# A change to a kernel

A Trainium2 kernel in Tile. Each change is traced through the code before it is run; then its result is given, and at the end why.

## The inputs

From the reference program:

~~~python
D_MODEL = 1024
BATCH = 1
SEQ = 256
DEPTH = 4
N_MIXERS = 3
N_CONV_LAYERS = (DEPTH + 2) // 3
N_DIL_LAYERS = (DEPTH + 1) // 3
N_RWKV_LAYERS = DEPTH // 3
CONV_WIDTH = 31
DIL_GROUPS = ((128, 1), (512, 4), (2048, 16))
DIL_HEADS = 16
DIL_HEAD_DIM = D_MODEL // DIL_HEADS
REL_BUCKETS = 32
REL_MAX_DIST = 2048
RWKV_HEAD = 64
RWKV_HEADS = D_MODEL // RWKV_HEAD
DECAY_LORA = 64
ICLR_LORA = 64
GATE_LORA = 128
RWKV_GN_EPS = 64e-5
MEM_LEN = 256
XATTN_HEADS = 4
XATTN_HEAD_DIM = D_MODEL // XATTN_HEADS
D_FF = 4 * D_MODEL
DEEPNORM_ALPHA = (2 * DEPTH) ** 0.25
DEEPNORM_BETA = (8 * DEPTH) ** -0.25
LN_EPS = 1e-5
kernel_name = "hybrid_conv_dilattn_rwkv7_deepnorm"
F32 = jnp.float32
~~~

The reference program's inputs, by name, type and shape:

~~~text
x: float32 [1, 256, 1024]
mem: float32 [1, 256, 1024]
rel_bias: float32 [32, 16]
a_w_in: float32 [2, 1024, 2048]
a_b_in: float32 [2, 2048]
a_dw: float32 [2, 31, 1024]
a_dw_b: float32 [2, 1024]
a_ln_g: float32 [2, 1024]
a_ln_b: float32 [2, 1024]
a_w_out: float32 [2, 1024, 1024]
a_b_out: float32 [2, 1024]
b_w_qkv: float32 [1, 1024, 9216]
b_w_out: float32 [1, 1024, 1024]
c_mu: float32 [1, 6, 1024]
c_w_rkv: float32 [1, 3, 1024, 1024]
c_w0: float32 [1, 1024]
c_w1: float32 [1, 1024, 64]
c_w2: float32 [1, 64, 1024]
c_a0: float32 [1, 1024]
c_a1: float32 [1, 1024, 64]
c_a2: float32 [1, 64, 1024]
c_g1: float32 [1, 1024, 128]
c_g2: float32 [1, 128, 1024]
c_k_k: float32 [1, 1024]
c_k_a: float32 [1, 1024]
c_r_k: float32 [1, 16, 64]
c_lnx_g: float32 [1, 1024]
c_lnx_b: float32 [1, 1024]
c_w_out: float32 [1, 1024, 1024]
x_w_q: float32 [4, 1024, 1024]
x_w_kv: float32 [4, 1024, 2048]
x_w_out: float32 [4, 1024, 1024]
m_w1: float32 [4, 1024, 4096]
m_w2: float32 [4, 4096, 1024]
ln_g: float32 [4, 3, 1024]
ln_b: float32 [4, 3, 1024]
~~~

## The kernel

This version passes the check below. Parts that the changes do not touch are left out, as marked.

~~~python
import math
from contextlib import ExitStack
import numpy as np
import concourse.bass as bass
import concourse.tile as tile
from concourse import mybir
from concourse._compat import with_exitstack
F32 = mybir.dt.float32
F32R = mybir.dt.float32r
I32 = mybir.dt.int32
AF = mybir.ActivationFunctionType
OP = mybir.AluOpType
AX = mybir.AxisListType
PSUM = bass.MemoryType.PSUM
P = 128
D = 1024
S = 256
KC = D // P
NT = S // P
DEPTH = 4
CW = 31
TAPS_PE = ((0, 0, 0, 8), (0, 10, 14, 14))
TAPS_SB = ((0, 0, 0, 0), (0, 0, 1, 1))
XH = 4
XE = 256
DFF = 4096
ALPHA = (2 * DEPTH) ** 0.25
LN_EPS = 1e-5
DIL = ((128, 1), (512, 4), (2048, 16))
DH = 16
DE = D // DH
BUCKETS = 32
REL_MAX = 2048
TW = 384
BIG = 1e30
RN = 64
GN_EPS = 64e-5
C0 = math.exp(-0.5)
RATIO = 4
SKEW = 3
TAIL = 2
FU = 3
LOP = 0
HB = 5
def bcast(ap, n=P):
    return bass.AP(tensor=ap.tensor, offset=ap.offset, ap=[[0, n]] + [list(x) for x in ap.ap])
def turns(work):
    work = list(work)
    while work:
        for g in list(work):
            try:
                next(g)
            except StopIteration:
                work.remove(g)
            else:
                yield
def weave(main, side=None, ratio=1):
    n = 0
    for _ in main:
        n += 1
        if side is not None and n % ratio == 0:
            next(side, None)
    for _ in side or ():
        pass
class Trunk:
    def __init__(self, ctx, tc, t):
        self.tc, self.nc, self.t = tc, tc.nc, t
        pool = lambda name, bufs, **kw: ctx.enter_context(tc.tile_pool(name=name, bufs=bufs, **kw))
        self.cst = pool("cst", 1)
        self.wp = pool("wp", 9)
        self.sb = pool("sb", 1)
        self.sm = pool("sm", 3)
        self.ps = pool("ps", 1, space=PSUM)
        self.dr = pool("dr", 1, space=bass.MemoryType.DRAM)
        nc = self.nc
        self.lo_eng = nc.vector
        ident = self.cst.tile([P, P], F32, name="ident")
        nc.gpsimd.memset(ident, 0.0)
        nc.gpsimd.affine_select(out=ident, in_=ident, compare_op=OP.not_equal, fill=1.0, base=0,
                                pattern=[[-1, P]], channel_multiplier=1)
        self.ident = ident
        ones = self.cst.tile([P, P], F32, name="ones")
        nc.vector.memset(ones, 1.0)
        self.ones = ones
        onesr = self.cst.tile([1, P], F32R, name="onesr")
        nc.scalar.copy(out=onesr, in_=ones[:1, :])
        self.onesr = onesr
        self.x = [self.cst.tile([P, D], F32, name=f"x{i}") for i in range(NT)]
        self.n = 0
    def A(self):
        return self.ps.tile([P, 512], F32, name="psA", tag="A", bufs=4)
    def B(self):
        return self.ps.tile([P, 512], F32, name="psB", tag="B", bufs=2)
    def T(self):
        return self.ps.tile([P, 512], F32, name="psT", tag="T", bufs=2)
    def g2(self, dt=F32):
        return self.sb.tile([P, 512], dt, name="g2", tag="g2", bufs=9)
    def xt(self):
        h = self.sb.tile([P, KC, S], F32R, name="xth", tag="xth", bufs=2)
        l = self.sb.tile([P, KC, S], F32R, name="xtl", tag="xtl", bufs=2)
        return h, l
    def chunk(self, src, shape, rows=P):
        nc = self.nc
        f = self.wp.tile([P, 1024], F32, name="ws", bufs=3)
        h = self.wp.tile([P, 1024], F32R, name="wh")
        l = self.wp.tile([P, 1024], F32R, name="wl")
        view = lambda a: a if shape is None else a.rearrange("p (a b) -> p a b", a=shape[0])
        nc.sync.dma_start(view(f)[:rows], src)
        nc.scalar.copy(out=h[:rows], in_=f[:rows])
        self.n += 1
        eng = nc.gpsimd if LOP and self.n % LOP == 0 else self.lo_eng
        eng.tensor_tensor(l[:rows], f[:rows], h.bitcast(F32)[:rows], op=OP.subtract)
        return view(h), view(l)
    def rows(self, w, k):
        return self.chunk(w[k * P:(k + 1) * P, :], None)
    def colunit(self, w, c0):
        return [self.chunk(w[q * 512:(q + 1) * 512, c0:c0 + 256].rearrange("(k p) n -> p k n", p=P), (4, 256))
                for q in range(2)]
    def split(self, hi, lo, src):
        self.nc.scalar.copy(out=hi, in_=src)
        self.nc.vector.tensor_tensor(lo, src, hi.bitcast(F32), op=OP.subtract)
    def gemm_tok(self, xt, t, ws, ps, k0=0, first=True, last=True):
        nc = self.nc
        xh, xl = xt
        n = len(ws)
        every = tuple(range(len(ps)))
        steps = [(k, every) for k in range(n)]
        if last:
            steps = steps[:-TAIL] + [(k, (j,)) for j in every for k in range(n - TAIL, n)]
        for k, js in steps:
            hi, lo = ws[k]
            a, b = xh[:, k0 + k, t * P:(t + 1) * P], xl[:, k0 + k, t * P:(t + 1) * P]
            for i, (l, r) in enumerate(((a, hi), (a, lo), (b, hi))):
                for j in js:
                    nc.tensor.matmul(ps[j], l, r[:, j * 512:(j + 1) * 512],
                                     start=first and k == 0 and i == 0, stop=last and k == n - 1 and i == 2)
    def gemm_feat(self, xt, unit, ps, toks=slice(0, S)):
        nc = self.nc
        xh, xl = xt[0][:, :, toks], xt[1][:, :, toks]
        for c in range(2):
            for k in range(KC):
                hi, lo = unit[k // 4]
                a, b = hi[:, k % 4, c * P:(c + 1) * P], lo[:, k % 4, c * P:(c + 1) * P]
                for i, (l, r) in enumerate(((a, xh[:, k, :]), (a, xl[:, k, :]), (b, xh[:, k, :]))):
                    nc.tensor.matmul(ps[:, c * S + toks.start:c * S + toks.stop], l, r, start=k == 0 and i == 0,
                                     stop=k == KC - 1 and i == 2)
    def gemm_unit(self, xt, unit, ps):
        nc = self.nc
        xh, xl = xt
        for m in range(2):
            for k in range(KC):
                hi, lo = unit[k // 4]
                a, b = xh[:, k, m * P:(m + 1) * P], xl[:, k, m * P:(m + 1) * P]
                for i, (l, r) in enumerate(((a, hi), (a, lo), (b, hi))):
                    nc.tensor.matmul(ps[:, m * 256:(m + 1) * 256], l, r[:, k % 4, :],
                                     start=k == 0 and i == 0, stop=k == KC - 1 and i == 2)
    def first_units(self, xt, t, units):
# ... lines 158 to 160 left out
        for n, unit in enumerate(units):
# ... lines 162 to 164 left out
            for k in range(KC):
                hi, lo = unit[k // 4]
                a, b = xh[:, k, t * P:(t + 1) * P], xl[:, k, t * P:(t + 1) * P]
                for i, (l, r) in enumerate(((a, hi), (a, lo), (b, hi))):
                    nc.tensor.matmul(out[-1][:, o], l, r[:, k % 4, :], start=k == 0 and i == 0,
                                     stop=k == KC - 1 and i == 2)
        return out
    def transposes(self, src4):
        pt = self.T()
        for i, b in enumerate(src4):
            self.pe_last = self.nc.tensor.transpose(pt[:, i * P:(i + 1) * P], b, self.ident).ins
        return pt
    def to_xt(self, xt, src, t):
        xh, xl = xt
        for q in range(2):
            pt = self.transposes([src[:, (4 * q + i) * P:(4 * q + i + 1) * P] for i in range(4)])
            self.split(xh[:, 4 * q:4 * q + 4, t * P:(t + 1) * P], xl[:, 4 * q:4 * q + 4, t * P:(t + 1) * P],
                       pt.rearrange("p (a b) -> p a b", a=4))
    def rsqrt(self, out, var, eps, n, pool=None):
        v = self.nc.vector
        pool = pool or self.sm
        a = pool.tile([P, n], F32, name="rs_a", tag=f"rs_a{n}")
        i = pool.tile([P, n], I32, name="rs_i", tag=f"rs_i{n}")
        s = pool.tile([P, n], F32, name="rs_s", tag=f"rs_s{n}")
# ... lines 189 to 191 left out
        if n == 1:
            v.tensor_scalar(a, var, eps, -0.5, op0=OP.add, op1=OP.mult)
            for _ in range(3):
                v.tensor_scalar(s, out, out, a, op0=OP.mult, op1=OP.mult)
                v.tensor_scalar(out, s, 1.5, out, op0=OP.add, op1=OP.mult)
            return
        v.tensor_scalar(a, a, -0.5, None, op0=OP.mult)
        for _ in range(3):
# ... lines 200 to 202 left out
    def load_gb(self, layer, which):
        g = self.sb.tile([P, D], F32, name="lng", tag="lng", bufs=1)
        b = self.sb.tile([P, D], F32, name="lnb", tag="lnb", bufs=1)
        self.nc.sync.dma_start(g, bcast(self.t["ln_g"][layer, which]))
        self.nc.sync.dma_start(b, bcast(self.t["ln_b"][layer, which]))
        return g, b
    def norm(self, t, ps, gb, xt):
        nc, v, x = self.nc, self.nc.vector, self.x[t]
        g, b = gb
        st = self.sm.tile([P, 2, 6], F32, name="bnst", tag="bnst")
        mv = self.sm.tile([P, 2], F32, name="bnmv", tag="bnmv")
        rs = self.sm.tile([P, 1], F32, name="bnrs", tag="bnrs")
        for j in range(2):
            xs = x[:, j * 512:(j + 1) * 512]
            v.scalar_tensor_tensor(xs, xs, ALPHA, ps[j], op0=OP.mult, op1=OP.add)
            v.bn_stats(st[:, j, :], xs)
        v.bn_aggr(mv, st)
        self.rsqrt(rs, mv[:, 1:2], LN_EPS, 1)
        for j in range(2):
            xs = x[:, j * 512:(j + 1) * 512]
            v.scalar_tensor_tensor(xs, xs, mv[:, 0:1], g[:, j * 512:(j + 1) * 512], op0=OP.subtract, op1=OP.mult)
            v.scalar_tensor_tensor(xs, xs, rs, b[:, j * 512:(j + 1) * 512], op0=OP.mult, op1=OP.add)
        if xt is not None:
            self.to_xt(xt, x, t)
    def project(self, oxt, w, gb, xt, pre=None):
        ws = [self.rows(w, k) for k in range(KC)]
        for t in range(NT):
            ps = [self.A(), self.A()]
            if pre is not None:
                pre(ps)
            self.gemm_tok(oxt, t, ws, ps, first=pre is None)
            self.norm(t, ps, gb, xt)
    def mem_t(self, pool=None, spare=False):
        if spare:
            mt = (self.sb.tile([P, KC, S], F32R, name="mth", tag="kt", bufs=2),
                  self.sb.tile([P, KC, S], F32R, name="mtl", tag="vt", bufs=2))
        elif pool is None:
            mt = self.xt()
        else:
            mt = pool.tile([P, KC, S], F32R, name="mth"), pool.tile([P, KC, S], F32R, name="mtl")
        for m in range(NT):
            mm = self.sb.tile([P, D], F32, name="memrow", tag="lng", bufs=1)
            self.nc.sync.dma_start(mm, self.t["mem"][0, m * P:(m + 1) * P, :])
            self.to_xt(mt, mm, m)
        return mt
    def kv_alloc(self):
        kt = self.sb.tile([P, KC, S], F32, name="kt", tag="kt", bufs=2)
        vt = self.sb.tile([P, NT, D], F32, name="vt", tag="vt", bufs=2)
        return kt, vt
    def kv_unit(self, layer, kv, u, mt):
        kt, vt = kv
        unit = self.colunit(self.t["x_w_kv"][layer], u * 256)
        ps = self.B()
        if u < 4:
            self.gemm_feat(mt, unit, ps)
            self.nc.scalar.copy(out=kt[:, 2 * u:2 * u + 2, :], in_=ps.rearrange("p (a b) -> p a b", a=2))
        else:
            self.gemm_unit(mt, unit, ps)
            self.nc.scalar.copy(out=vt[:, :, (u - 4) * 256:(u - 3) * 256], in_=ps.rearrange("p (a b) -> p a b", a=2))
    def xattn(self, layer, kv, xt, xt_out):
        nc, v, t_ = self.nc, self.nc.vector, self.t
        kt, vt = kv
        gb = self.load_gb(layer, 1)
        sc = XE ** -0.5
        oxt = self.xt()
        v3 = lambda a: a.rearrange("p (a b) -> p a b", a=2)
        qs, pts = {}, {}
        def query(h, unit):
            ps = self.B()
            self.gemm_feat(xt, unit, ps)
            q = qs[h] = self.g2()
            nc.scalar.copy(out=q, in_=ps)
        def scores(h):
            q = v3(qs.pop(h))
            sp = self.A()
            for t in range(NT):
                for e in range(2):
                    nc.tensor.matmul(sp[:, t * S:(t + 1) * S], q[:, e, t * P:(t + 1) * P], kt[:, 2 * h + e, :],
                                     start=e == 0, stop=e == 1)
            mx = self.sm.tile([P, 2], F32, name="mx", tag="mx")
            den = self.sm.tile([P, 2], F32, name="den", tag="den")
            v.tensor_reduce(out=mx, in_=v3(sp), axis=AX.X, op=OP.max)
            v.tensor_scalar(mx, mx, -sc, None, op0=OP.mult)
            p_ = self.g2()
            for t in range(NT):
                o = slice(t * S, (t + 1) * S)
# ... lines 289 to 294 left out
        def values(h):
            p_ = pts.pop(h)
            pt = self.transposes([p_[:, (2 * t + m) * P:(2 * t + m + 1) * P] for m in range(NT) for t in range(NT)])
            pT = v3(self.g2())
            nc.scalar.copy(out=pT, in_=v3(pt))
            op = self.B()
            for c in range(2):
                for m in range(NT):
                    nc.tensor.matmul(op[:, c * S:(c + 1) * S], vt[:, m, (2 * h + c) * P:(2 * h + c + 1) * P],
                                     pT[:, m, :], start=m == 0, stop=m == 1)
            self.split(oxt[0][:, 2 * h:2 * h + 2, :], oxt[1][:, 2 * h:2 * h + 2, :], v3(op))
        w = t_["x_w_q"][layer]
        units = [self.colunit(w, h * 256) for h in range(FU)]
        for h in range(FU):
            qs[h] = self.g2()
        for t in range(NT):
            for i, ps in enumerate(self.first_units(xt, t, units)):
                n = min(2, FU - 2 * i)
                q = self.g2()
                nc.scalar.copy(out=q[:, :n * 256], in_=ps[:, :n * 256])
                pt = self.transposes([q[:, c * P:(c + 1) * P] for c in range(2 * n)])
                for h in range(n):
                    v.tensor_copy(v3(qs[2 * i + h])[:, :, t * P:(t + 1) * P], v3(pt[:, h * 256:(h + 1) * 256]))
        for h in range(FU, XH):
            query(h, self.colunit(w, h * 256))
        scores(0)
# ... lines 321 to 326 left out
        values(3)
        self.project(oxt, t_["x_w_out"][layer], gb, xt_out)
    def mlp(self, layer, xt, xt_out):
        nc, t_ = self.nc, self.t
        gb = self.load_gb(layer, 2)
        ctx = ExitStack()
        mp = ctx.enter_context(self.tc.tile_pool(name="mp", bufs=1))
        w1, w2 = t_["m_w1"][layer], t_["m_w2"][layer]
        NU = DFF // 256
        hs, ws = {}, {}
        def hidden(u):
            hs[u] = mp.tile([P, 2, S], F32R, name="hth", bufs=HB), mp.tile([P, 2, S], F32R, name="htl", bufs=HB)
            return hs[u]
        def up(u):
            ps = self.B()
            self.gemm_feat(xt, self.colunit(w1, u * 256), ps)
            r = self.g2()
            nc.scalar.activation(r, ps, AF.Relu)
            nc.scalar.activation(r, r, AF.Square)
            self.split(*hidden(u), r.rearrange("p (a b) -> p a b", a=2))
        def down(u, t):
            if u not in ws:
                ws[u] = [self.rows(w2, 2 * u + i) for i in range(2)]
            self.gemm_tok(hs[u], t, ws[u], acc[t], first=u == 0, last=u == NU - 1)
        units = [self.colunit(w1, u * 256) for u in range(FU)]
        h01 = [hidden(u) for u in range(FU)]
        for t in range(NT):
            for i, ps in enumerate(self.first_units(xt, t, units)):
                n = min(2, FU - 2 * i)
                r = self.g2()
                nc.scalar.activation(r[:, :n * 256], ps[:, :n * 256], AF.Relu)
                nc.scalar.activation(r[:, :n * 256], r[:, :n * 256], AF.Square)
                pt = self.transposes([r[:, c * P:(c + 1) * P] for c in range(2 * n)])
                for u in range(n):
                    self.split(*(a[:, :, t * P:(t + 1) * P] for a in h01[2 * i + u]),
                               pt[:, u * 256:(u + 1) * 256].rearrange("p (a b) -> p a b", a=2))
        acc = [[self.A(), self.A()] for _ in range(NT)]
        up(FU)
        for u in range(NU - SKEW):
            for t in range(NT):
                down(u, t)
            if u + FU + 1 < NU:
                up(u + FU + 1)
        for u in range(NU - SKEW + FU + 1, NU):
            up(u)
        for t in range(NT):
            for u in range(NU - SKEW, NU):
                down(u, t)
            self.norm(t, acc[t], gb, xt_out)
        ctx.close()
    def conv_cols(self, j, cp):
        nc, t_ = self.nc, self.t
        cols = cp.tile([P, 3, P], F32, name="ccols", tag="ccols", bufs=1)
        pt = self.T()
        dw = t_["a_dw"][j].rearrange("w (c p) -> (w c) p", p=P)
        for q in range(3):
            raw = cp.tile([P, P], F32, name="craw", tag="craw", bufs=1)
# ... lines 384 to 396 left out
    def conv(self, layer, j, xt, xt_out, fill):
# ... lines 398 to 400 left out
        cp = ctx.enter_context(self.tc.tile_pool(name="cp", bufs=1))
        dwc, oth = self.conv_cols(j, cp)
        w = t_["a_w_in"][j]
        LP = CW - 1
        xtok = [cp.tile([P, D], F32, name=f"cxtok{t}") for t in range(NT)]
        st = [cp.tile([P, 4, 6], F32, name=f"cst{t}") for t in range(NT)]
        def glu(u):
# ... lines 408 to 417 left out
            hp = cp.tile([P, 2, LP + S], F32, name="chp", tag="chp", bufs=4)
# ... lines 419 to 423 left out
        def taps_off(u, hp):
            n = TAPS_PE[j][u]
            acc = self.A() if n or not TAPS_SB[j][u] else None
            for c in range(2):
# ... lines 428 to 431 left out
                for k in range(n):
                    m = cp.tile([P, S], F32, name="cprod", bufs=3)
# ... lines 434 to 471 left out
        for t in range(NT):
            mv = self.sm.tile([P, 2], F32, name="cmv", tag="bnmv")
            rs = self.sm.tile([P, 1], F32, name="crs", tag="bnrs")
# ... lines 475 to 488 left out
        def pre(ps):
            for i, r in enumerate((boh[:1], bol[:1])):
                for n in range(2):
                    nc.tensor.matmul(ps[n], self.onesr, r[:, n * 512:(n + 1) * 512], start=i == 0, stop=False)
        self.project(oxt, t_["a_w_out"][j], gb, xt_out, pre=pre)
        ctx.close()
    def dil_table(self, pool):
        nc, t_ = self.nc, self.t
        G = len(DIL)
        rb = pool.tile([BUCKETS + 1, DH], F32, name="relb", bufs=1)
        nc.vector.memset(rb, 1.0)
        nc.sync.dma_start(rb[:BUCKETS, :], t_["rel_bias"])
        oh = self.sb.tile([P, G, TW], F32, name="onehot", tag="kt", bufs=2)
        nc.sync.dma_start(oh[:BUCKETS + 1], t_["rel_onehot"])
        tab = self.dr.tile([G, DH, TW], F32, name="reltab")
# ... lines 504 to 510 left out
    def dilated(self, layer, j, xt, xt_out):
        nc, v, t_ = self.nc, self.nc.vector, self.t
        G = len(DIL)
        gb = self.load_gb(layer, 0)
        ctx = ExitStack()
        dp = ctx.enter_context(self.tc.tile_pool(name="dp", bufs=1))
        tab = self.dil_table(dp)
        w = t_["b_w_qkv"][j]
        hks = self.sb.tile([P, 2, 4, S], F32, name="hks", tag="kt", bufs=2)
        sbs = self.sb.tile([P, 2, 1024], F32, name="sbs", tag="vt", bufs=2)
        qk, vv, pr, pts = {}, {}, {}, {}
        oxt = self.xt()
        def qk_unit(hp, g, c):
            c0 = (g * 3 + c) * D + hp * P
            hi, lo = self.chunk(w[:, c0:c0 + P].rearrange("(k p) n -> p k n", p=P), (KC, P))
            ps = self.B()[:, :S]
            for k in range(KC):
                for i, (l, r) in enumerate(((hi, xt[0]), (hi, xt[1]), (lo, xt[0]))):
                    nc.tensor.matmul(ps, l[:, k, :], r[:, k, :], start=k == 0 and i == 0, stop=k == KC - 1 and i == 2)
            o = qk[hp, g, c] = dp.tile([P, S], F32, name="qk", bufs=12)
            if c == 0:
                nc.scalar.mul(out=o, in_=ps, mul=DE ** -0.5)
            else:
                nc.scalar.copy(out=o, in_=ps)
        def v_unit(hq, g):
            u = self.colunit(w, (g * 3 + 2) * D + hq * 256)
            ps = self.B()
            self.gemm_unit(xt, u, ps)
            o = vv[hq, g] = dp.tile([P, NT, 256], F32, name="vv", bufs=5)
            nc.scalar.copy(out=o, in_=ps.rearrange("p (a b) -> p a b", a=2))
        def rev(hk, g0, n, top, w_):
            a = hk[:, g0:g0 + n, top:top + 1]
            return bass.AP(tensor=a.tensor, offset=a.offset,
                           ap=[list(a.ap[0]), [S, n], [-1, w_]])
        def softmax(sv, parts, n):
            mx = None
            o = 0
            for ps, bi, k in parts:
                m2 = self.sm.tile([P, 1], F32, name="dmx", tag="dmx", bufs=4)
                v.tensor_tensor_reduce(out=sv[:, o:o + k], in0=ps, in1=bi, scale=1.0,
                                       scalar=-3e38 if mx is None else mx, op0=OP.add, op1=OP.max, accum_out=m2)
                mx, o = m2, o + k
            den = self.sm.tile([P, 1], F32, name="dden", tag="dden", bufs=4)
            nm = self.sm.tile([P, 1], F32, name="dnm", tag="dnm", bufs=4)
# ... lines 555 to 558 left out
        def scores(h):
# ... lines 560 to 562 left out
            hk = hks[:, h % 2]
            nc.sync.dma_start(hk[:, :G, :], bass.AP(tensor=tab.tensor, offset=tab.offset + h * TW,
                                                    ap=[[1, P], [DH * TW, G], [1, S]]))
            s1 = [self.A(), self.A()]
            s0 = self.B()
            for g in range(G):
                nc.tensor.matmul(s1[g // 2][:, (g % 2) * S:(g % 2 + 1) * S], q[g][r, P:], k[g][r, :], start=True, stop=True)
            for g in range(G):
                nc.tensor.matmul(s0[:, g * P:(g + 1) * P], q[g][r, :P], k[g][r, :P], start=True, stop=True)
            p1 = sbs[:, h % 2, :G * S]
            p0 = self.g2()
            softmax(p1, [(s1[0], rev(hk, 0, 2, S - 1, S), 2 * S), (s1[1][:, :S], rev(hk, 2, 1, S - 1, S), S)], G * S)
            softmax(p0, [(s0[:, :G * P], rev(hk, 0, G, P - 1, P), G * P)], G * P)
            pr[h] = p0, p1
        def flip(h):
            p0, p1 = pr.pop(h)
            pts[h] = []
            for g in range(G):
                tp = self.T()
                for i, b in enumerate((p0[:, g * P:(g + 1) * P], p1[:, g * S:g * S + P], p1[:, g * S + P:(g + 1) * S])):
                    nc.tensor.transpose(tp[:, i * P:(i + 1) * P], b, self.ident)
                pt = self.g2()
                (nc.scalar.copy if g % 2 else v.tensor_copy)(out=pt[:, :3 * P], in_=tp[:, :3 * P])
                pts[h].append(pt)
        def values(hp):
            op = self.B()
            for g in range(G):
                for m, o, i in ((0, slice(0, S), slice(0, S)), (1, slice(P, S), slice(S, S + P))):
                    for h in (2 * hp, 2 * hp + 1):
                        ro = DE * (h % 2)
                        hl = h % 4
                        nc.tensor.matmul(op[ro:ro + DE, o], vv[h // 4, g][:, m, hl * DE:(hl + 1) * DE],
                                         pts[h][g][:, i], start=g == 0 and m == 0, stop=g == G - 1 and m == 1)
            self.split(oxt[0][:, hp, :], oxt[1][:, hp, :], op[:, :S])
        def units(hp):
            if hp < DH // 2:
                for g in range(G):
                    if hp % 2 == 0:
                        v_unit(hp // 2, g)
                        yield
                    for c in range(2):
                        qk_unit(hp, g, c)
                        yield
        for _ in units(0):
            pass
        for hp in range(DH // 2):
            nx = units(hp + 1)
            scores(2 * hp)
            if hp:
                flip(2 * hp - 1)
            next(nx, None)
            if hp:
                values(hp - 1)
            next(nx, None)
            scores(2 * hp + 1)
            next(nx, None)
            flip(2 * hp)
            for _ in nx:
                pass
        flip(DH - 1)
        values(DH // 2 - 1)
        self.project(oxt, t_["b_w_out"][j], gb, xt_out)
        ctx.close()
    def slab(self, i, shape, dt=F32, name="slab"):
        f = self.wp.tile([P, 1024], dt, name=name, tag=("wh", "wl")[i])
        names = "abcd"[:len(shape)]
        return f.rearrange(f"p ({' '.join(names)}) -> p {' '.join(names)}", **dict(zip(names, shape)))
    def rwkv(self, layer, j, xt, xt_out):
        nc, v, t_ = self.nc, self.nc.vector, self.t
        NH = 4
        HN = RN
        top = ExitStack()
        rp = top.enter_context(self.tc.tile_pool(name="rp", bufs=1))
        raw = self.g2()
        for i, nm in enumerate(("c_k_k", "c_k_a", "c_w0", "c_a0")):
            nc.sync.dma_start(raw[8 * i:8 * i + 8, :P], t_[nm][j].rearrange("(c p) -> c p", p=P))
        nc.sync.dma_start(raw[32:40, :P], t_["c_r_k"][j].rearrange("(c h) n -> c (h n)", c=KC))
        nc.sync.dma_start(raw[40:88, :P], t_["c_mu"][j].rearrange("m (c p) -> (m c) p", p=P))
        cps = self.T()
        nc.tensor.transpose(cps[:, :88], raw[:88, :P], self.ident[:88, :88])
        cols = rp.tile([P, 96], F32, name="rcols")
        nc.vector.tensor_copy(cols[:, :88], cps[:, :88])
        v.tensor_scalar(cols[:, 88:96], cols[:, 8:16], -1.0, 1.0, op0=OP.mult, op1=OP.add)
        col = lambda kind, c: cols[:, kind * 8 + c:kind * 8 + c + 1]
        KKc, KAc, W0c, A0c, RKc, MU, KA1 = 0, 1, 2, 3, 4, 5, 11
        msk = rp.tile([P, 2, P], F32, name="rmsk")
        nc.sync.dma_start(msk, t_["rwkv_masks"][:, :2])
        lmk = self.slab(1, (8, P), name="rlmk")
        nc.sync.dma_start(lmk[:, :7], t_["rwkv_masks"][:, 2:])
        sel = rp.tile([P, 2, NH], F32, name="rsel")
        nc.sync.dma_start(sel, t_["rwkv_sel"])
        L1 = self.slab(0, (KC, P), name="rl1")
        G1 = self.slab(0, (KC, P), name="rg1")
        nc.sync.dma_start(L1[:, :, :64], t_["c_w1"][j].rearrange("(k p) n -> p k n", p=P))
        nc.sync.dma_start(L1[:, :, 64:], t_["c_a1"][j].rearrange("(k p) n -> p k n", p=P))
        nc.sync.dma_start(G1, t_["c_g1"][j].rearrange("(k p) n -> p k n", p=P))
        L2 = self.slab(0, (D,), name="rl2")
        G2 = self.slab(0, (D,), name="rg2")
        nc.sync.dma_start(L2[:64, :], t_["c_w2"][j])
        nc.sync.dma_start(L2[64:, :], t_["c_a2"][j])
        nc.sync.dma_start(G2, t_["c_g2"][j])
        XF = [self.slab(1, (4, S), name="rxf") for _ in range(2)]
        XX = [self.slab(1, (4, S), name="rxx") for _ in range(2)]
        for c in range(KC):
            f, d = XF[c // 4][:, c % 4, :], XX[c // 4][:, c % 4, :]
            v.tensor_tensor(f, xt[0].bitcast(F32)[:, c, :], xt[1].bitcast(F32)[:, c, :], op=OP.add)
            v.tensor_tensor(d[:, 1:], f[:, :S - 1], f[:, 1:], op=OP.subtract)
            v.tensor_scalar(d[:, :1], f[:, :1], -1.0, None, op0=OP.mult)
        def mix(m, c):
            o = self.g2()[:, :S]
            v.scalar_tensor_tensor(o, XX[c // 4][:, c % 4, :], col(MU + m, c), XF[c // 4][:, c % 4, :],
                                   op0=OP.mult, op1=OP.add)
            return o
        XK, XR = self.xt(), self.xt()
        XV = (self.sb.tile([P, KC, S], F32R, name="xvh", tag="kt", bufs=2),
              self.sb.tile([P, KC, S], F32R, name="xvl", tag="vt", bufs=2))
        def mixes(m, dst):
            for c in range(KC):
                self.split(dst[0][:, c, :], dst[1][:, c, :], mix(m, c))
        mixes(1, XK)
        lps = self.B()
        gps = self.B()
        for c in range(KC):
            nc.tensor.matmul(lps[:64, :S], L1[:, c, :64], mix(3, c), start=c == 0, stop=c == KC - 1)
        H = rp.tile([P, S], F32, name="rH")
        nc.scalar.activation(H[:64, :], lps[:64, :S], AF.Tanh)
        aps = self.T()
        for c in range(KC):
            nc.tensor.matmul(aps[64:, :S], L1[:, c, 64:], mix(4, c), start=c == 0, stop=c == KC - 1)
        nc.scalar.copy(out=H[64:, :], in_=aps[64:, :S])
        for c in range(KC):
            nc.tensor.matmul(gps[:, :S], G1[:, c, :], mix(5, c), start=c == 0, stop=c == KC - 1)
        hg = rp.tile([P, S], F32, name="rhg")
        nc.scalar.activation(hg, gps[:, :S], AF.Sigmoid)
        mixes(0, XR)
        mixes(2, XV)
        w = t_["c_w_rkv"][j]
        ysb = [self.sb.tile([P, D], F32, name=f"rys{i}", tag=("lng", "lnb")[i], bufs=1) for i in range(NT)]
        q_ = {}
        v3 = lambda a: a.rearrange("p (a b) -> p a b", b=P)
        def unit(hq):
            st = q_[hq] = {}
            c0 = 2 * hq
            uk = self.colunit(w[1], hq * 256)
            psk = self.B()
            self.gemm_feat(XK, uk, psk)
            yield
            psw, psa = self.T(), self.T()
            sg, a = self.g2(), self.g2()
            for c in range(2):
                o = slice(c * S, (c + 1) * S)
                f = slice((c0 + c) * P, (c0 + c + 1) * P)
                nc.tensor.matmul(psw[:, o], L2[:64, f], H[:64, :], start=True, stop=True)
                nc.tensor.matmul(psa[:, o], L2[64:, f], H[64:, :], start=True, stop=True)
                nc.scalar.activation(sg[:, o], psw[:, o], AF.Sigmoid, bias=col(W0c, c0 + c))
                nc.scalar.activation(a[:, o], psa[:, o], AF.Sigmoid, bias=col(A0c, c0 + c))
            cs = rp.tile([P, 4, P + 1], F32, name="rcs", bufs=1)
            nc.gpsimd.memset(cs[:, :, :1], 0.0)
# ... lines 721 to 723 left out
            cr = self.sm.tile([P, 2, 4], F32, name="rcr", tag="rcr")
            v.tensor_scalar(cr[:, 0, :], cs[:, :, 64], C0, None, op0=OP.mult)
            v.tensor_scalar(cr[:, 1, :], cs[:, :, 64], -C0, None, op0=OP.mult)
            ep = rp.tile([P, 4, P + 1], F32, name="rep", bufs=1)
            em = rp.tile([P, 4, P + 1], F32, name="rem", bufs=1)
# ... lines 729 to 731 left out
            ssc = self.sm.tile([P, 2], F32, name="rssc", tag="rssc")
            for c in range(2):
                v.tensor_tensor(ssc[:, c:c + 1], ep[:, 2 * c, P:], em[:, 2 * c + 1, :1], op=OP.mult)
            yield
            kk, sq, k2 = self.g2(), self.g2(), self.g2()
            for c in range(2):
                o = slice(c * S, (c + 1) * S)
# ... lines 739 to 742 left out
            AR = self.slab(0, (4, 2, P), name="rar")
            BK = self.slab(1, (2, 4, P), name="rbk")
# ... lines 745 to 750 left out
            psr = self.B()
            self.gemm_feat(XR, ur, psr)
            v.tensor_tensor(AR[:, :, 1, :], v3(psr), ep[:, :, 1:], op=OP.mult)
            yield
            rk = self.g2()
            for c in range(2):
                o = slice(c * S, (c + 1) * S)
                v.scalar_tensor_tensor(rk[:, o], psr[:, o], col(RKc, c0 + c), k2[:, o], op0=OP.mult, op1=OP.mult)
            pss = self.T()
            for i, src in enumerate((sq, rk)):
                for t in range(NT):
                    for c in range(2):
# ... lines 763 to 765 left out
            rb = rp.tile([P, 16], F32, name="rrb", bufs=2)
# ... lines 767 to 771 left out
            psv = self.B()
            self.gemm_unit(XV, uv, psv)
            vv = rp.tile([P, NT, 256], F32, name="rvv", bufs=2)
            nc.scalar.copy(out=vv, in_=psv.rearrange("p (a b) -> p a b", a=2))
            yield
            ptk = self.transposes([BK[:, i, 2 * c, :] for i in range(2) for c in range(2)])
            tok = rp.tile([P, 2, 256], F32, name="rtok", bufs=1)
            v.tensor_tensor(tok[:, 0].rearrange("p (h n) -> p h n", n=HN),
                            ptk[:, :256].rearrange("p (h n) -> p h n", n=HN),
                            rb[:, :NH].unsqueeze(2).to_broadcast([P, NH, HN]), op=OP.mult)
            nc.scalar.copy(out=tok[:, 1], in_=ptk[:, 256:])
            st.update(AR=AR, BK=BK, rb=rb, vv=vv, tok=tok, ssc=ssc)
        def solve(hq, t):
            st = q_[hq]
            AR, BK, rb = st["AR"], st["BK"], st["rb"]
            W = self.sb.tile([P, NH, 2, 2, P], F32, name="rW", tag=("kt", "vt")[t], bufs=2)
            nc.gpsimd.memset(W[64:, :, :, :, :64].rearrange("p a b c d -> p (a b c) d"), 0.0)
# ... lines 789 to 802 left out
            LT = W[:, :, 0, 0, :]
            Z = v3(self.g2())
# ... lines 805 to 808 left out
            X = v3(self.g2())
            nc.scalar.copy(out=X, in_=v3(self.transposes([Z[:, h, :] for h in range(NH)])))
            for m in range(3, 9):
# ... lines 812 to 815 left out
                Y = v3(self.g2())
# ... lines 817 to 819 left out
                if m == 8:
                    for h in range(NH):
                        nc.tensor.matmul(dp[:, h, :], Y[:, h, :], Z[:, h, :], start=True, stop=True)
                    v.tensor_tensor(Z, Z, dp, op=OP.add)
                    break
                for h in range(NH):
                    nc.tensor.matmul(dp[:, h, :], Z[:, h, :], Y[:, h, :], start=True, stop=True)
                v.tensor_tensor(X, X, dp, op=OP.add)
                yield
                nc.scalar.copy(out=Z, in_=v3(self.transposes([X[:, h, :] for h in range(NH)])))
            st["W", t], st["Z", t] = W, Z
        def apply(hq, t):
            st = q_[hq]
            AR, vv, tok, rb = st["AR"], st["vv"], st["tok"], st["rb"]
            W, Z = st["W", t], st["Z", t]
            lg = rp.tile([P, 2, 256], F32, name="rlnx", bufs=1)
            for i, nm in enumerate(("c_lnx_g", "c_lnx_b")):
                nc.sync.dma_start(lg[:, i], bcast(t_[nm][j, hq * 256:(hq + 1) * 256]))
            h4 = lambda a: a.rearrange("p (h n) -> p h n", n=HN)
            ru = self.A()
            rs = self.g2()
            V = h4(vv[:, t])
            S1 = st.get("S1")
            rows = lambda hl: slice(HN * (hl % 2), HN * (hl % 2) + HN)
            def acc(out, terms, first=True, more=False):
                for n, (l, r) in enumerate(terms):
                    nc.tensor.matmul(out, l, r, start=first and n == 0, stop=not more and n == len(terms) - 1)
            def with_state(out, ar, terms):
                for c in range(2):
                    for hl in (2 * c, 2 * c + 1):
                        acc(out[:, hl * HN:(hl + 1) * HN], terms(hl), first=t == 0 or hl == 2 * c, more=t == 1)
                    if t:
                        nc.tensor.matmul(out[:, c * P:(c + 1) * P], AR[:, 2 * c + t, ar, :], S1[:, c, :],
                                         start=False, stop=True)
            R, U = h4(ru[:, :256]), h4(ru[:, 256:])
            Rs, Us = h4(rs[:, :256]), h4(rs[:, 256:])
            with_state(ru[:, :256], 0, lambda hl: [(W[:, hl, 1, 0, :], V[:, hl, :])])
            nc.scalar.copy(out=Rs, in_=R)
            yield
            for hl in range(NH):
                acc(U[:, hl, :], [(Z[:, hl, :], Rs[:, hl, :])])
            nc.scalar.copy(out=Us, in_=U)
            yield
            yg = self.A()
            Y = h4(yg[:, :256])
            with_state(yg[:, :256], 1, lambda hl: [(W[:, hl, 1, 1, :], V[:, hl, :]), (W[:, hl, 0, 1, :], Us[:, hl, :])])
            if t == 0:
                sp = self.T()[:, :2 * HN].rearrange("p (c n) -> p c n", c=2)
# ... lines 868 to 870 left out
                S1 = st["S1"] = rp.tile([P, 2, P], F32, name="rS1", bufs=2)
                nc.gpsimd.memset(S1, 0.0)
                for hl in range(NH):
                    c, r = hl // 2, rows(hl)
                    v.tensor_scalar(S1[r, c, r], sp[r, c, :], st["ssc"][r, c:c + 1], None, op0=OP.mult)
            yield
            gp = self.B()
            nc.tensor.matmul(gp[:, :256], hg[:, t * P:(t + 1) * P], G2[:, hq * 256:(hq + 1) * 256], start=True, stop=True)
            s4 = self.sm.tile([P, NH], F32, name="rs4", tag="rs4")
            r4 = self.sm.tile([P, NH], F32, name="rr4", tag="rr4")
            yc, t2 = self.g2()[:, :256], self.g2()[:, :256]
            bc = lambda a: a.unsqueeze(2).to_broadcast([P, NH, HN])
            v.tensor_reduce(out=s4, in_=Y, axis=AX.X, op=OP.add)
            v.tensor_scalar(s4, s4, -1.0 / HN, None, op0=OP.mult)
# ... lines 885 to 887 left out
            v.tensor_scalar(s4, s4, 1.0 / HN, None, op0=OP.mult)
            self.rsqrt(r4, s4, GN_EPS, NH)
            v.tensor_tensor(h4(yc), h4(yc), bc(r4), op=OP.mult)
            v.tensor_tensor(yc, yc, lg[:, 0], op=OP.mult)
            v.tensor_tensor(yc, yc, lg[:, 1], op=OP.add)
            v.tensor_tensor(h4(t2), V, bc(rb[:, 8 + t * NH:8 + (t + 1) * NH]), op=OP.mult)
            v.tensor_tensor(yc, yc, t2, op=OP.add)
            v.tensor_tensor(ysb[t][:, hq * 256:(hq + 1) * 256], yc, gp[:, :256], op=OP.mult)
        def chain(hq):
            yield from turns([solve(hq, t) for t in range(NT)])
            for t in range(NT):
                yield from apply(hq, t)
        weave(unit(0))
        for hq in range(4):
            weave(chain(hq), unit(hq + 1) if hq < 3 else None, RATIO)
        oxt = self.xt()
        for t in range(NT):
            self.to_xt(oxt, ysb[t], t)
        gb = self.load_gb(layer, 0)
        self.project(oxt, t_["c_w_out"][j], gb, xt_out)
        top.close()
def buckets(d):
    n = np.maximum(d, 0)
    ex = BUCKETS // 2
    nf = np.maximum(n, 1).astype(np.float32)
    large = ex + (np.log(nf / np.float32(ex)) / np.float32(math.log(REL_MAX / ex)) * (BUCKETS - ex)).astype(np.int32)
    return np.where(n < ex, n, np.minimum(large, BUCKETS - 1))
def consts():
    oh = np.zeros((BUCKETS + 1, len(DIL), TW), np.float32)
    d = np.arange(TW) - (P - 1)
    b = buckets(d)
    for g, (win, dil) in enumerate(DIL):
        ok = (d >= 0) & (d <= win) & (d % dil == 0)
        oh[b[ok], g, np.nonzero(ok)[0]] = 1.0
        oh[BUCKETS, g, ~ok] = -BIG
    p, f = np.arange(P)[:, None], np.arange(P)[None, :]
    mk = np.zeros((P, 9, P), np.float32)
    mk[:, 0] = p < f
    mk[:, 1] = p <= f
    mk[:, 2] = (p // 2 == f // 2) & (p % 2 == 0) & (f % 2 == 1)
    for i in range(6):
        b = 2 << i
        mk[:, 3 + i] = (p // (2 * b) == f // (2 * b)) & (p // b % 2 == 1) & (f // b % 2 == 0)
    sel = np.zeros((P, 2, 4), np.float32)
    for c in range(2):
        sel[:RN, c, 2 * c] = 1.0
        sel[RN:, c, 2 * c + 1] = 1.0
    return {"rel_onehot": oh, "rwkv_masks": mk, "rwkv_sel": sel}
@with_exitstack
def tile_trunk(ctx: ExitStack, tc: tile.TileContext, t: dict, out: bass.AP, stop: int = 99, layers=tuple(range(DEPTH))):
    nc = tc.nc
    k = Trunk(ctx, tc, t)
    for i in range(NT):
        nc.sync.dma_start(k.x[i], t["x"][0, i * P:(i + 1) * P, :])
    xt = k.xt()
    for i in range(NT):
        k.to_xt(xt, k.x[i], i)
    n = 0
    kv = {}
    done = False
    fill = []
    def memory(ls, spare):
        mt = k.mem_t(spare=spare)
        for l in ls:
            kv[l] = k.kv_alloc()
        return [lambda l=l, u=u: k.kv_unit(l, kv[l], u, mt) for l in ls for u in range(8)]
    for layer in layers:
        if layer % 3 == 0 and not fill:
            fill = memory((0, 1) if layer == 0 else (layer,), layer > 0)
        for part in ("mix", "xattn", "mlp"):
            if n >= stop:
                break
            n += 1
            last = layer == DEPTH - 1 and part == "mlp"
            xo = None if last else k.xt()
            if part == "mix" and layer % 3 == 0:
                k.conv(layer, layer // 3, xt, xo, fill)
                fill = []
            elif part == "mix" and layer % 3 == 1:
                k.dilated(layer, layer // 3, xt, xo)
            elif part == "mix":
                k.rwkv(layer, layer // 3, xt, xo)
            elif part == "xattn":
                if layer not in kv:
                    with tc.tile_pool(name="kvp", bufs=1) as kvp:
                        mt = k.mem_t(kvp)
                        kv[layer] = k.kv_alloc()
                        for u in range(8):
                            k.kv_unit(layer, kv[layer], u, mt)
                k.xattn(layer, kv[layer], xt, xo)
            else:
                if layer == 2:
                    fill = memory((3,), True)
                k.mlp(layer, xt, xo)
                if fill:
                    for _ in range(2):
                        fill.pop(0)()
            xt = xo
    for i in range(NT):
        nc.sync.dma_start(out[0, i * P:(i + 1) * P, :], k.x[i])
_INS = ["x", "mem", "rel_bias", "a_w_in", "a_b_in", "a_dw", "a_dw_b", "a_ln_g", "a_ln_b", "a_w_out", "a_b_out",
        "b_w_qkv", "b_w_out", "c_mu", "c_w_rkv", "c_w0", "c_w1", "c_w2", "c_a0", "c_a1", "c_a2", "c_g1", "c_g2",
        "c_k_k", "c_k_a", "c_r_k", "c_lnx_g", "c_lnx_b", "c_w_out",
        "x_w_q", "x_w_kv", "x_w_out", "m_w1", "m_w2", "ln_g", "ln_b"]
_OUTS = [((1, S, D), "float32")]
def kernel(**inputs):
    import concourse.bacc as _bacc
    from concourse.bass_utils import run_bass_kernel_spmd as _run
    nc = _bacc.Bacc("TRN2", target_bir_lowering=False, num_devices=1)
    arrays, t = {}, {}
    data = {name: inputs[name] for name in _INS}
    data.update(consts())
    for name, a in data.items():
        a = np.ascontiguousarray(a)
        arrays[f"in_{name}_dram"] = a
        t[name] = nc.dram_tensor(f"in_{name}_dram", a.shape, mybir.dt.from_np(a.dtype), kind="ExternalInput").ap()
    outs = [nc.dram_tensor(f"out_{i}_dram", shape, mybir.dt.from_np(np.dtype(dtype)), kind="ExternalOutput").ap()
            for i, (shape, dtype) in enumerate(_OUTS)]
    with tile.TileContext(nc) as tc:
        tile_trunk(tc, t, outs[0])
    r = _run(nc, [arrays], core_ids=[0])
    got = tuple(r.results[0][f"out_{i}_dram"] for i in range(len(_OUTS)))
    return got[0]
~~~

## The check

Each version is built for the chip and then run in the instruction-level simulator with its race detector on. The run must end, and the outputs must be finite and agree with the reference within bounds. A version can fail by a data race, a semaphore race, a deadlock, NaN or inf, wrong values, a read of memory that it has not written, or a refusal by the build. The simulator fills memory that was never written with NaN and refuses most reads of bytes that still belong to an earlier tile. Tile gives a tile its slot at its first write; tiles of one tag take their slots in the order in which the code first writes them, while other ready work may be reordered; a deadlock over slots is found when the kernel is built.

## Change 1, to the kernel above

~~~diff
--- before.py
+++ after.py
@@ -1,3 +1,4 @@
+import itertools
 import math
 from contextlib import ExitStack
 import numpy as np
@@ -37,9 +38,10 @@
 GN_EPS = 64e-5
 C0 = math.exp(-0.5)
 RATIO = 4
+FILLS = (2, 2, 2)
 SKEW = 3
 TAIL = 2
-FU = 3
+FU = 4
 LOP = 0
 HB = 5
 def bcast(ap, n=P):
@@ -249,16 +251,21 @@
         kt = self.sb.tile([P, KC, S], F32, name="kt", tag="kt", bufs=2)
         vt = self.sb.tile([P, NT, D], F32, name="vt", tag="vt", bufs=2)
         return kt, vt
-    def kv_unit(self, layer, kv, u, mt):
-        kt, vt = kv
+    def kv_unit(self, layer, kv, u, mt, stage=None):
         unit = self.colunit(self.t["x_w_kv"][layer], u * 256)
         ps = self.B()
-        if u < 4:
-            self.gemm_feat(mt, unit, ps)
-            self.nc.scalar.copy(out=kt[:, 2 * u:2 * u + 2, :], in_=ps.rearrange("p (a b) -> p a b", a=2))
+        (self.gemm_feat if u < 4 else self.gemm_unit)(mt, unit, ps)
+        if stage is not None:
+            o = self.g2()
+            self.nc.scalar.copy(out=o, in_=ps)
+            self.nc.sync.dma_start(stage[u], o)
         else:
-            self.gemm_unit(mt, unit, ps)
-            self.nc.scalar.copy(out=vt[:, :, (u - 4) * 256:(u - 3) * 256], in_=ps.rearrange("p (a b) -> p a b", a=2))
+            self.nc.scalar.copy(out=self.kv_part(kv, u), in_=ps.rearrange("p (a b) -> p a b", a=2))
+    def kv_part(self, kv, u):
+        return kv[0][:, 2 * u:2 * u + 2, :] if u < 4 else kv[1][:, :, (u - 4) * 256:(u - 3) * 256]
+    def kv_load(self, kv, us, stage):
+        for u in us:
+            self.nc.sync.dma_start(self.kv_part(kv, u), stage[u].rearrange("p (a b) -> p a b", a=2))
     def xattn(self, layer, kv, xt, xt_out):
         nc, v, t_ = self.nc, self.nc.vector, self.t
         kt, vt = kv
@@ -627,7 +634,7 @@
         f = self.wp.tile([P, 1024], dt, name=name, tag=("wh", "wl")[i])
         names = "abcd"[:len(shape)]
         return f.rearrange(f"p ({' '.join(names)}) -> p {' '.join(names)}", **dict(zip(names, shape)))
-    def rwkv(self, layer, j, xt, xt_out):
+    def rwkv(self, layer, j, xt, xt_out, fill):
         nc, v, t_ = self.nc, self.nc.vector, self.t
         NH = 4
         HN = RN
@@ -680,6 +687,9 @@
             for c in range(KC):
                 self.split(dst[0][:, c, :], dst[1][:, c, :], mix(m, c))
         mixes(1, XK)
+        fills = iter(fill)
+        fill_ = lambda n: [f() for f in itertools.islice(fills, n)]
+        fill_(FILLS[0])
         lps = self.B()
         gps = self.B()
         for c in range(KC):
@@ -694,8 +704,10 @@
             nc.tensor.matmul(gps[:, :S], G1[:, c, :], mix(5, c), start=c == 0, stop=c == KC - 1)
         hg = rp.tile([P, S], F32, name="rhg")
         nc.scalar.activation(hg, gps[:, :S], AF.Sigmoid)
+        fill_(FILLS[1])
         mixes(0, XR)
         mixes(2, XV)
+        fill_(FILLS[2])
         w = t_["c_w_rkv"][j]
         ysb = [self.sb.tile([P, D], F32, name=f"rys{i}", tag=("lng", "lnb")[i], bufs=1) for i in range(NT)]
         q_ = {}
@@ -906,6 +918,7 @@
         gb = self.load_gb(layer, 0)
         self.project(oxt, t_["c_w_out"][j], gb, xt_out)
         top.close()
+        fill_(8)
 def buckets(d):
     n = np.maximum(d, 0)
     ex = BUCKETS // 2
@@ -951,9 +964,20 @@
         for l in ls:
             kv[l] = k.kv_alloc()
         return [lambda l=l, u=u: k.kv_unit(l, kv[l], u, mt) for l in ls for u in range(8)]
-    for layer in layers:
+    def staged(l):
+        mt = k.mem_t(spare=True)
+        st = k.dr.tile([8, P, 512], F32, name="kvst")
+        def last(us):
+            kv[l] = k.kv_alloc()
+            k.kv_load(kv[l], [u for u in range(8) if u not in us], st)
+            for u in us:
+                k.kv_unit(l, kv[l], u, mt)
+        return [lambda u=u: k.kv_unit(l, None, u, mt, st) for u in range(8)] + [lambda: last(())]
+    for i, layer in enumerate(layers):
         if layer % 3 == 0 and not fill:
             fill = memory((0, 1) if layer == 0 else (layer,), layer > 0)
+        elif layer % 3 == 2 and not fill:
+            fill = staged(layer)
         for part in ("mix", "xattn", "mlp"):
             if n >= stop:
                 break
@@ -966,7 +990,8 @@
             elif part == "mix" and layer % 3 == 1:
                 k.dilated(layer, layer // 3, xt, xo)
             elif part == "mix":
-                k.rwkv(layer, layer // 3, xt, xo)
+                k.rwkv(layer, layer // 3, xt, xo, fill)
+                fill = []
             elif part == "xattn":
                 if layer not in kv:
                     with tc.tile_pool(name="kvp", bufs=1) as kvp:
@@ -976,12 +1001,14 @@
                             k.kv_unit(layer, kv[layer], u, mt)
                 k.xattn(layer, kv[layer], xt, xo)
             else:
-                if layer == 2:
+                nx = layers[i + 1] if i + 1 < len(layers) else None
+                if nx == 3:
                     fill = memory((3,), True)
+                elif nx == 2:
+                    fill = staged(2)
                 k.mlp(layer, xt, xo)
-                if fill:
-                    for _ in range(2):
-                        fill.pop(0)()
+                for _ in range(2 if fill else 0):
+                    fill.pop(0)()
             xt = xo
     for i in range(NT):
         nc.sync.dma_start(out[0, i * P:(i + 1) * P, :], k.x[i])
~~~

### Trace

1. The hunks, in order.
- `import itertools`; `FILLS = (2, 2, 2)`; `FU` goes from 3 to 4, which touches `colunit` counts (tags `wh`, `wl`, 9 slots each), `qs` (tag `g2`, 9 slots) and `hidden` (`HB` = 5).
- `kv_unit` gains `stage`: PSUM tag B, then a `g2` tile, then a DMA to DRAM. `kv_part` and `kv_load` are new.
- `rwkv` gains `fill` and runs 2, 2, 2 fills in its prologue, then `fill_(8)` after `top.close()`.
- `staged(l)` calls `mem_t(spare=True)` (tags `kt`, `vt`, 2 slots each), allocates the DRAM tile `kvst` and returns 9 closures.
- `fill = staged(2)` is made before the mlp of layer 1, and two fills are popped after it.

2. Does `FU = 4` exhaust `wh`/`wl`? Four `colunit` calls give 8 `wh` and 8 `wl` tiles, all read by `first_units` for both t. In layers 0 and 1 no slab is live, so 8 fit in 9. The slabs of `rwkv` have their last readers inside `rwkv`, before `xattn`. This closes.

3. `g2` in `xattn`: four `qs` tiles live, plus transient `q`. `range(FU, XH)` is empty and `qs[0..3]` are all filled, with n = min(2, 4 - 2i) = 2 for i = 0, 1. Five or six of 9 slots are used. The PSUM allocation of `first_units` is left out and is not judged.

4. `hth` in `mlp` with `HB = 5`. `h01` takes units 0 to 3 and `up(4)` takes the fifth slot. `up(5)` is written after `down(0, t)`, which frees unit 0. At u = 10, `up(15)` follows `down(10)`, so 11 to 15 are live: five. `range(18, 16)` is empty. Every unit 0 to 15 is produced and the count never passes 5.

5. Tag `kt` (`vt` mirrors it), first writes in code order through layer 1.
- `kv[0].kt` and `kv[1].kt` are written by the fills inside conv. `kv[0].kt` is released after `xattn` of layer 0.
- `oh` takes that slot in `dil_table`, then `hks`, last read in `scores(15)`.
- `kv[1].kt` is released after `xattn` of layer 1.
- `nx == 2` at layer 1 runs `staged(2)`, and `mem_t(spare=True)` writes `mth` (tag `kt`) and `mtl` (tag `vt`) before `mlp`. One slot is taken, one is free.

6. When is `mth` released? It is read by every staged `kv_unit`. The list holds units 0 to 7 and `last(())`. Two pops after the mlp run units 0 and 1. At layer 2 `fill` has 7 entries, so `staged` is not called again. `fill_(FILLS[0])` runs units 2, 3; `FILLS[1]` runs 4, 5; `FILLS[2]` runs 6, 7. `fill_(8)` finds only `last`. So the final reads of `mth` come after `mixes(2, XV)` and before `unit(0)`.

7. Tag `kt` inside `rwkv`. `xvh` is first written in `mixes(2, XV)` and takes the free slot beside `mth`. Units 6 and 7 finish and release `mth`. `solve(hq, 0)` allocates `rW` under `("kt", "vt")[t]` and gets that slot, one W at a time per tag, next to `xvh`. W of `hq + 1` follows `apply(hq)`. `last` writes `kv[2].kt` after both are done. In layer 2's mlp, `memory((3,), True)` puts `mth` and `kv[3].kt` in the two slots once `xattn` has released `kv[2].kt`. No cycle on these tags.

8. Tags `wh`/`wl` during the prologue fills, where slabs share them. `slab(0)` uses `wh`, `slab(1)` uses `wl`.
- `wh`: `L1`, `G1`, `L2`, `G2`, four tiles. A unit adds two: 6 of 9.
- `wl`: `lmk`, `XF` twice, `XX` twice, five tiles, the last four live until `mixes(2, XV)`. A unit adds two, and the next unit's two may be prefetched: 9 of 9.
- The tiles of unit 2 are read by `gemm_feat(mt, unit, ps)`, whose inputs exist already, so they free without needing a later tile. A slot goes to whichever tile is written first from the free pool, so long-lived slabs do not block a fixed position. It is tight but closes.

9. PSUM tag B, two slots. Units 2 and 3 precede `lps`. `gps` is first written after `lps` has been read by the Tanh. Units 4 and 5 follow the Sigmoid that reads `gps`. Each of these B tiles has its reader written directly after it, so in the prologue B never waits on later work.

10. Tag `g2` in the fills. `o` is freed by `dma_start(stage[u], o)` on the sync queue. That DMA waits for the ScalarE copy, which waits for matmuls whose weight DMAs stand earlier on the same queue. Later weight loads wait behind it, which costs time but forms no cycle. `raw` was consumed by its transpose before.

11. Tags `xth` and `lng`. `mem_t(spare=True)` takes no `xth` slot. In `rwkv`, `xo` is first written only in `project`; `XK` sits beside `xt`, and `XR` takes the slot of `xt` after `XF` is formed. The fills do not touch these. `memrow` shares the single `lng` slot: it follows the `lng` of `xattn`, released by `norm`, and precedes `load_gb` in `mlp`; its readers are the transposes in `to_xt`.

12. The DRAM stage. `st` is [8, 128, 512] float32. `stage[u]` is written whole from `o`, itself written whole from `ps` ([128, 512], both halves produced by `gemm_feat` or `gemm_unit`). `last(())` loads all 8 units. Source [128, 2, 256] matches `kv_part`: `kt[:, 2u:2u+2, :]` and `vt[:, :, 256 columns]`, the same layout as the old direct copy. Both sides are float32, so no cast lands on the sync queue. The Trainium skill's page "DMA: Bandwidth & Descriptors" warns that a shared queue does not order a write and a later read. The order comes from `st = k.dr.tile(...)`: it is a pool tile, tracked like `reltab`, so Tile puts a wait between the store and the load. All of `kt` and `vt` is written before `xattn`, and `layer not in kv` is false for layer 2.

13. Space. The `kvp` pool (two tiles of 8 KiB per partition) is never opened now, since layers 0 to 3 are all in `kv`. No new SBUF tag appears; the `i` of `enumerate` shadows nothing still in use.

14. Weighing. No fault follows from the printed lines. The narrowest slot counts are `wl` at 9 of 9 in step 8, `wh` at 8 of 9 with `FU = 4`, and `hth` at 5 of 5; each frees through readers written earlier. The riskiest new access is the `kv_load` read of `kvst`, closed by `st = k.dr.tile([8, P, 512], F32, name="kvst")`. The residual risk is a slot deadlock at build, through the left-out lines of `first_units`. The forecast is a pass.

Verdict before the run: it passes the check (chance of passing: 77 in 100).

### Result

The version passed the check.

## Why change 1 passed

A near version deadlocked:

~~~text
DeadlockException: Deadlock detected!
Tile rS1_13598 (needed by I-13599, InstMemset from kernel.py::884) is waiting for a slot of tag 'rS1' (without tag= or offset=, a tile's tag is its name) of pool 'rp' (bufs=2); all of that tag's slots are held by rS1_12184, rS1_12891.
Tile rlnx_12224 (needed by I-12225, InstDMACopy from kernel.py::849) is waiting for a slot of tag 'rlnx' (without tag= or offset=, a tile's tag is its name) of pool 'rp' (bufs=1); all of that tag's slots are held by rlnx_12151.
Tile rW_11579 (needed by I-11580, InstMemset from kernel.py::800) is waiting for a slot of tag 'kt' of pool 'sb' (bufs=2); all of that tag's slots are held by mth_8873, xvh_10883.
[cut]
~~~

From that version to this one:

~~~diff
--- before.py
+++ after.py
@@ -39,5 +39,5 @@
 C0 = math.exp(-0.5)
 RATIO = 4
-FILLS = (2, 2, 0)
+FILLS = (2, 2, 2)
 SKEW = 3
 TAIL = 2
~~~

The change holds on the two slots of tag `kt` in pool `sb`. `staged` writes `mth` into one, `mixes(2, XV)` writes `xvh` into the other, and `solve` then asks for `rW` under `("kt", "vt")[t]`. `xvh` is read until the last `unit`, so `rW` can only take the slot of `mth`, which frees after its last reader, staged unit 7.

The rule comes from the code and the message: with `bufs=2`, every reader of `mth` must be able to finish without waiting on `solve`. Two pops after the mlp plus `FILLS = (2, 2, 2)` make 8 units, all written before `weave(unit(0))`; `fill_(8)` keeps only `last`.

With `FILLS = (2, 2, 0)` only 6 units precede `unit(0)`. Units 6 and 7 move to `fill_(8)` after `top.close()`. Their `wh` and `wl` tiles come in code order behind those of `project`, and their B and `g2` tiles behind those of `apply`; `project` needs `apply`, which needs `rW`. The message shows the wait: `rW_11579` waits for 'kt', held by `mth_8873` and `xvh_10883`. The waits of `rlnx_12224` and `rS1_13598` likely follow from it, since their holders are read in `apply`. The message is cut, so which shared tag closes the cycle is not named. The build finds this deadlock, so no program results. A chip run: not run.

The trace in hindsight. Steps 6 and 7 decided it: 2 + 2 + 2 + 2 units leave only `last` for `fill_(8)`, so `mth` frees before `rW` needs its slot. No printed line refutes a step. Step 14 ranked `wl`, `wh` and `hth` as narrowest and named the `kv_load` read as riskiest; the near version shows the tight place was `kt` at 2 of 2. Steps 2 and 3 rested partly on left-out lines of `first_units`, step 7 on those of `solve` and `unit`. Step 12 inferred DRAM tracking from `reltab`. The result settles the slot doubt over `first_units` and shows no race on `kvst` in the simulator.

To carry over. When deferred work reads a tile that borrows a slot of a two-slot tag, count the deferred calls and check that the last one is written before a third tile of that tag is first written while the second is still live.
